# A change to a kernel

A Trainium2 kernel in Tile. Each change is traced through the code before it is run; then its result is given, and at the end why.

## The inputs

From the reference program:

~~~python
D_MODEL = 1024
BATCH = 1
SEQ = 128
DEPTH = 2
DEC_BATCH = 1
DEC_SEQ = 512
PAST_LEN = 128
GRID_W = 64
D_MIX = D_MODEL
A_HEADS = 4
A_QK = 64
A_V = 2 * A_QK
A_WIDTH = A_HEADS * A_V
B_HEADS = 4
B_DK = 64
B_DV = 64
B_WIDTH = B_HEADS * B_DV
B_QKV = B_HEADS * (2 * B_DK + B_DV)
C_HEADS = 4
C_DK = 64
C_DV = 64
C_KEYS = C_HEADS * C_DK
C_WIDTH = C_HEADS * C_DV
SHORT_CONV = 3
DELTA_CHUNK = 64
HGRN_CHUNK = 16
Q_BLOCK = 128
ROPE_BASE = 10000.0
D_FF = ((8 * D_MODEL // 3 + 255) // 256) * 256
ALPHA = (2 * DEPTH) ** 0.25
BETA_INIT = (8 * DEPTH) ** -0.25
LN_EPS = 1e-5
RMS_EPS = 1e-6
IN_SPLITS = (A_HEADS * 2 * A_QK, A_HEADS * 2 * A_QK, A_WIDTH,
             B_QKV, B_WIDTH, 2 * B_HEADS, 2 * B_HEADS,
             C_KEYS, 2 * C_KEYS, C_WIDTH, C_WIDTH)
D_IN = sum(IN_SPLITS)
kernel_name = 'hybrid_diff_delta_hgrn2_dit_step'
~~~

The reference program's inputs, by name, type and shape:

~~~text
x_prompt: float32 [1, 128, 1024]
x_sample: float32 [1, 512, 1024]
cache_attn_k: float32 [1, 2, 128, 4, 128]
cache_attn_v: float32 [1, 2, 128, 4, 128]
state_delta: float32 [1, 2, 2, 4, 64, 64]
state_hgrn: float32 [1, 2, 2, 4, 64, 64]
c: float32 [1, 1024]
c_ctx: float32 [1024]
w_mod: float32 [2, 1024, 6144]
b_mod: float32 [2, 6144]
w_in: float32 [2, 1024, 3856]
conv_w: float32 [2, 3, 768]
delta_a_log: float32 [2, 2, 4]
delta_dt_bias: float32 [2, 2, 4]
delta_norm: float32 [2, 64]
hgrn_lb: float32 [2, 2, 256]
hgrn_norm: float32 [2, 64]
diff_lambda: float32 [2, 4, 64]
diff_norm: float32 [2, 128]
w_out: float32 [2, 1024, 1024]
ln_g: float32 [2, 2, 1024]
ln_b: float32 [2, 2, 1024]
w_ffn_in: float32 [2, 1024, 5632]
w_ffn_out: float32 [2, 2816, 1024]
~~~

## The kernel

This version passes the check below. Parts that the changes do not touch are left out, as marked.

~~~python
import math
from contextlib import ExitStack
import numpy as np
import concourse.bass as bass
import concourse.tile as tile
from concourse import mybir
from concourse._compat import with_exitstack
F32 = mybir.dt.float32
F32R = mybir.dt.float32r
U8 = mybir.dt.uint8
AF = mybir.ActivationFunctionType
ALU = mybir.AluOpType
AX = mybir.AxisListType
PSUM = bass.MemoryType.PSUM
DRAM = bass.MemoryType.DRAM
P = 128
D = 1024
DEPTH = 2
NLAT = 512
NPRO = 128
NTOK = NLAT + NPRO
NT = NTOK // P
# ... lines 23 to 27 left out
HT = NTOK // 2
AH = 4
ALPHA = (2 * DEPTH) ** 0.25
LN_EPS = 1e-5
RMS_EPS = 1e-6
GRID_W = 64
C_AQ, C_AK, C_AV, C_BQKV, C_BG, C_CQ, C_CF, C_CI = 0, 512, 1024, 1536, 2304, 2576, 2832, 3344
NB = 272
# ... lines 36 to 42 stand in the diff
_CONST = {}
def _const_arrays():
    if _CONST:
        return _CONST["f"], _CONST["m"], _CONST["o"]
    r = np.arange(P)[:, None]
    t = np.arange(P)[None, :]
    same = (r // 64) == (t // 64)
    rc = r % 64
    tc = np.arange(64)[None, :]
    parts = {
        "ident": r == t,
        "sel": np.concatenate([r % 32 == 0, r % 32 == 1], 1),
        "bo": np.concatenate([r < 64, r >= 64], 1),
        "identc": rc == tc,
# ... lines 57 to 62 left out
        "mstr": np.concatenate([rc > tc, rc < tc], 1),
        "blk": (rc // 16) == (tc // 16),
        "tri": np.concatenate([((rc // 16) == (tc // 16)) & (rc > tc), ((rc // 16) == (tc // 16)) & (rc < tc)], 1),
        "eye": (r % 16) == np.arange(16)[None, :],
        "minc": np.concatenate([rc <= tc, rc >= tc], 1),
    }
    lv = []
    for b in (16, 32):
        blk = (rc // (2 * b)) == (tc // (2 * b))
        up_r, up_t = (rc // b) % 2, (tc // b) % 2
        lv += [blk & (up_r == 1) & (up_t == 0), blk & (up_r == 0) & (up_t == 1)]
    parts["lvl"] = np.concatenate(lv, 1)
    half, nf = 32, 16
# ... lines 76 to 78 left out
    pos = np.where((d < half)[:, None], (tok // GRID_W)[None, :], (tok % GRID_W)[None, :]).astype(np.float32)
    ang = pos * inv_freq[d % nf][:, None]
    sgn = np.where((d % half) < nf, -1.0, 1.0).astype(np.float32)[:, None]
    parts["cos"] = np.cos(ang)
    parts["sin"] = np.sin(ang) * sgn
    offs, cols, n = {}, [], 0
    for k, a in parts.items():
        a = np.ascontiguousarray(np.broadcast_to(a, (P, a.shape[1])).astype(np.float32))
# ... lines 87 to 93 stand in the diff
    return _CONST["f"], _CONST["m"], _CONST["o"]
@with_exitstack
def tile_trunk(
    ctx: ExitStack,
    tc: tile.TileContext,
    x_prompt, x_sample, cache_attn_k, cache_attn_v, state_delta, state_hgrn, c, c_ctx,
    w_mod, b_mod, w_in, conv_w, delta_a_log, delta_dt_bias, delta_norm, hgrn_lb, hgrn_norm,
    diff_lambda, diff_norm, w_out, ln_g, ln_b, w_ffn_in, w_ffn_out, constf, constm,
    y_prompt, y_sample, new_attn_k, new_attn_v, new_state_delta, new_state_hgrn,
):
# ... lines 104 to 106 left out
    cp = ctx.enter_context(tc.tile_pool(name="cp", bufs=1, side="left"))
    praw = ctx.enter_context(tc.tile_pool(name="praw", bufs=3, side="left"))
    phl = ctx.enter_context(tc.tile_pool(name="phl", bufs=4, side="left"))
    HL = {"seq": [(phl, "hl", 4)], "i": 0}
    dr = ctx.enter_context(tc.tile_pool(name="dr", bufs=1, space=DRAM))
    PS = {}
    psp = ctx.enter_context(tc.tile_pool(name="ps", bufs=1, space=PSUM))
# ... lines 114 to 120 left out
        PSQ["tiles"] = PSQ["pool"].__enter__()
# ... lines 122 to 127 left out
    def ps_next(cls, shape, name):
# ... lines 129 to 131 left out
        pair = t in ("Q", "R")
# ... lines 133 to 135 left out
        ps = (psp if t[0] == "P" else PSQ["tiles"]).tile(shape, F32, tag=f"ps_{t}", name=name)
# ... lines 137 to 139 left out
    def psS(cls, name):
        ps = ps_next(cls, [P, 512], name)
        return ps[:, 0, :] if len(ps.shape) == 3 else ps
    psum_banks(True)
    psum_phase(t=PP2 + RR, m=PP1, x=QQ)
    V, A, G, S = nc.vector, nc.scalar, nc.gpsimd, nc.sync
    def mm(out, lhsT, rhs, start=True, stop=True, **kw):
        nc.tensor.matmul(out, lhsT, rhs, start=start, stop=stop, **kw)
    def tt(eng, out, a, b, op):
        return eng.tensor_tensor(out, a, b, op)
    def bc(ap, axis, n):
        a = ap.unsqueeze(axis)
        sh = list(a.shape)
        sh[axis] = n
        return a.to_broadcast(sh)
    loaded = {}
    def load_consts(pool, first, last):
        names = list(offs)
        names = names[names.index(first):names.index(last) + 1]
        a, b = offs[first][0], offs[last][1]
        t = pool.tile([P, b - a], F32, tag=f"c_{first}", name=f"c_{first}")
# ... lines 161 to 163 left out
    def K(name):
        return loaded[name]
# ... lines 166 to 176 left out
    xT = xTp.tile([P, 2, KT, NTOK], F32R, name="xT0")
# ... lines 178 to 181 left out
    load_consts(cp, "ident", "identc")
    ident = K("ident")
    cm = cp.tile([P, KT, 32], F32, name="cm")
    G.memset(cm, 0.0)
    psc = psS("x", "ps_c")
    nc.tensor.transpose(psc[:, :2 * KT], crow, ident[:2 * KT, :2 * KT])
# ... lines 188 to 190 left out
    prow = cp.tile([NR, P], F32, tag="prow", name="prow")
# ... lines 192 to 196 left out
    pcol = cp.tile([P, NR], F32, name="pcol")
# ... lines 198 to 200 left out
    AFFINE = ((V, V), (G, G))
    SHARED = [(3, 3), 3]
    def raw_unit(src, kt, n):
        raw = praw.tile([P, 1024], F32, tag="raw", name="raw")
        rv = raw[:, :kt * n].rearrange("p (k n) -> p k n", k=kt)
        S.dma_start(rv, src)
# ... lines 207 to 213 left out
    def unit(src, kt, n):
        raw, _ = raw_unit(src, kt, n)
        seq = [x_ for x_ in HL["seq"] for _ in range(x_[2])]
        hp_, tag, n_ = seq[HL["i"] % len(seq)]
        hl = hp_.tile([P, 2, 1024], F32R, tag=tag, bufs=n_, name="hl")
        HL["i"] += 1
        with behind():
            A.copy(hl[:, 0, :kt * n], raw[:, :kt * n])
            tt(V, hl[:, 1, :kt * n], raw[:, :kt * n], hl[:, 0, :kt * n].bitcast(F32), ALU.subtract)
        return hl[:, :, :kt * n].rearrange("p x (k n) -> p x k n", k=kt)
    PASSES = ((0, 0), (0, 1), (1, 0))
    def gemm_Ts(us, xT, name):
        out = [[] for _ in us]
        for h in range(2):
            for j, u in enumerate(us):
                ps = psS("g", f"{name}_{j}_{h}")
                for k in range(KT):
                    for i, (wi, xi) in enumerate(PASSES):
                        mm(ps[:, :320], u[:, wi, k, :], xT[:, xi, k, h * 320:(h + 1) * 320],
# ... lines 233 to 237 left out
    def gemm_N(ps, n, aT, tau, units, first=True, last=True):
        tot = sum(len(ks) for _, ks in units)
        j = 0
        for u, ks in units:
            for i, k in enumerate(ks):
                for q, (wi, xi) in enumerate(PASSES):
                    mm(ps[:, :n], (aT(xi, k) if callable(aT) else aT[:, xi, k])[:, tau * P:(tau + 1) * P], u[:, wi, i, :],
# ... lines 245 to 250 left out
    def bg_units(l):
        return [(rowunit(w_in[l], k0, nk, C_BG, NB), list(range(k0, k0 + nk))) for k0, nk in ((0, 3), (3, 3), (6, 2))]
    xr = ip.tile([P, KT, NTOK], F32, name="xr")
# ... lines 254 to 260 left out
    def load_x(tau):
        xt = ip.tile([P, D], F32, tag="xt", bufs=5, name=f"xt{tau}")
        S.dma_start(xt, xin(0, tau))
        for ka in (0, 4):
            pv = psS("t", f"pti{tau}_{ka}").rearrange("p (b t) -> p b t", t=P)
            for k in range(4):
                nc.tensor.transpose(pv[:, k, :], xt[:, (ka + k) * P:(ka + k + 1) * P], ident)
            o = xr[:, ka:ka + 4, tau * P:(tau + 1) * P]
            if ka:
                V.tensor_copy(o, pv)
            else:
                A.copy(o, pv)
    def piece():
        g, i, pc = pieces.pop(0)
        ps = psS("m", f"psm0_{i}_{g}")
        for k in range(KT):
            mm(ps[32 * (k % 4):32 * (k % 4) + 32, :256], cm[:, k, :], pc[:, k, :], start=(k < 4), stop=(k >= 4))
        ms = ip.tile([P, 256], F32, tag="msi", bufs=2, name=f"msi{g}_{i}")
        V.tensor_copy(ms, ps[:, :256])
        pq = psS("x", f"pmc{g}_{i}")
        for hf in range(2):
            mm(pq[:, 2 * hf:2 * hf + 2], ms[:, hf * P:(hf + 1) * P], K("sel"))
        ks = slice(2 * g, 2 * g + 2)
        V.scalar_tensor_tensor(mcol[:, i, ks], pq[:, :4].rearrange("p (h j) -> p h j", j=2), float(i),
                               bc(bcol[:, i, ks], 2, 2), ALU.add, ALU.add)
        if i == 0:
            for k in range(2 * g, 2 * g + 2):
                for j, cs in enumerate((slice(0, NLAT), slice(NLAT, NTOK))):
# ... lines 289 to 294 left out
    ps0 = psS("x", "ps_par")
    nc.tensor.transpose(ps0[:, :NR], prow, ident[:NR, :NR])
# ... lines 297 to 303 left out
    load_x(4)
    bgu = None
    for g in range(1, 4):
        load_piece(g, 1)
        piece()
        load_piece(g, 0)
# ... lines 310 to 319 stand in the diff
    lbs = cp.tile([P, 2, 2], F32, name="lbs")
    tt(V, lbm, lbx[:, :, 0, :], lbx[:, :, 1, :], ALU.max)
    for l in range(DEPTH):
        tt(V, lbe[:, :, l, :], lbx[:, :, l, :], lbm, ALU.subtract)
    A.activation(lbe, lbe, AF.Exp)
    tt(V, lbs, lbe[:, :, 0, :], lbe[:, :, 1, :], ALU.add)
# ... lines 326 to 328 left out
    lbv = cp.tile([P, DEPTH, 2, 2], F32, name="lbv")
    lbi = cp.tile([P, DEPTH, 2, 2], F32, name="lbi")
# ... lines 331 to 335 left out
    onesj = cp.tile([P, 2, 32], F32, tag="prow", name="onesj")
# ... lines 337 to 339 left out
    nhalf = cp.tile([P, 8], F32, name="nhalf")
    G.memset(nhalf, -0.5)
    prm = []
    for l in range(DEPTH):
        d = {}
        lam_init = 0.8 - 0.6 * math.exp(-0.3 * l)
        dl = cp.tile([P, 2, 2, 64], F32, tag="dl", name=f"dl{l}")
        S.dma_start(dl.rearrange("p a b d -> p (a b d)"),
                    diff_lambda[l].rearrange("f d -> (f d)").partition_broadcast(P))
        pr = cp.tile([P, 2, 64], F32, tag="dlp", name=f"dlp{l}")
        tt(V, pr, dl[:, :, 0, :], dl[:, :, 1, :], ALU.mult)
        sm = cp.tile([P, 2], F32, tag="dls", name=f"dls{l}")
        V.tensor_reduce(sm, pr, axis=AX.X, op=ALU.add)
        A.activation(sm, sm, AF.Exp)
        d["nlam"] = cp.tile([P, 1], F32, name=f"nlam{l}")
        tt(V, d["nlam"], sm[:, 1:2], sm[:, 0:1], ALU.subtract)
        V.tensor_scalar_add(d["nlam"], d["nlam"], -lam_init)
        d["dn"] = cp.tile([P, P], F32, name=f"dn{l}")
        S.dma_start(d["dn"], diff_norm[l].partition_broadcast(P))
        V.tensor_scalar_mul(d["dn"], d["dn"], 1.0 - lam_init)
        for nm, src in (("bn", delta_norm), ("cn", hgrn_norm)):
            d[nm] = cp.tile([P, 64], F32, name=f"{nm}{l}")
            S.dma_start(d[nm], src[l].partition_broadcast(P))
        ga = cp.tile([P, 2, 2, 4], F32, tag="ga", name=f"ga{l}")
# ... lines 364 to 367 left out
        d["ea"] = cp.tile([P, 2, 2, 2], F32, name=f"ea{l}")
        d["dt"] = cp.tile([P, 2, 2, 2], F32, name=f"dt{l}")
        for nm, i in (("ea", 0), ("dt", 1)):
            V.tensor_copy(d[nm], ga[:, i].rearrange("p d (a e) -> p e d a", e=2))
# ... lines 372 to 375 left out
    xs2 = [dr.tile([NTOK, D], F32, name=f"xf_{l}") for l in range(DEPTH - 1)]
    osc = [dr.tile([NTOK, 256], F32, name=f"osc{l}") for l in range(DEPTH)]
    gsc = [dr.tile([NTOK, 512], F32, name=f"gsc{l}") for l in range(DEPTH)]
    vsc = [dr.tile([NTOK, 512], F32, name=f"vsc{l}") for l in range(DEPTH)]
    cqs = [dr.tile([256, NTOK], F32, name=f"cqs{l}") for l in range(DEPTH)]
    cfs = [dr.tile([512, NTOK], F32, name=f"cfs{l}") for l in range(DEPTH)]
    cis = [dr.tile([NTOK, 256], F32, name=f"cis{l}") for l in range(DEPTH)]
    qksc = [dr.tile([2, AH, P, NTOK], F32, name=f"qksc{l}") for l in range(DEPTH)]
    qkhi = [dr.tile([2, AH, P, NLAT], F32, name=f"qkhi{l}") for l in range(DEPTH)]
    bm = cp.tile([P, 256], F32, name="mbias")
    G.memset(bm, 0.0)
    QR = [slice(j, j + 97, 32) for j in range(2)]
    def modulation(l, vecs):
        for i in vecs:
# ... lines 390 to 392 left out
            ps = psS("m", f"psm{l}_{i}")
            for k in range(KT):
                raw, _ = raw_unit(w_mod[l][k * P:(k + 1) * P, i * D:(i + 1) * D].unsqueeze(1), 1, D)
                for g in range(4):
                    mm(ps[32 * g:32 * g + 32, :256], cm[:, k, :], raw[:, g * 256:(g + 1) * 256],
# ... lines 398 to 400 left out
            ms = cp.tile([P, 256], F32, tag="ms", name=f"ms{l}_{i}")
# ... lines 402 to 405 left out
    def rowload(pool, src, tag, t=None):
        if t is None:
            t = pool.tile([P, D], F32, tag=tag, bufs=1, name=tag)
        S.dma_start(t, src.partition_broadcast(P))
# ... lines 410 to 412 left out
    def to_T(src, xT, tau, name, groups=((0, 4), (4, 8)), k0=0, cls="t"):
        for ka, kb in groups:
            nk = kb - ka
            pv = psS(cls, f"{name}_{ka}")[:, :nk * P].rearrange("p (b t) -> p b t", t=P)
            for k in range(nk):
                nc.tensor.transpose(pv[:, k, :], src[:, (ka + k - k0) * P:(ka + k + 1 - k0) * P], ident)
            hi = xT[:, 0, ka:kb, tau * P:(tau + 1) * P]
            last = [A.copy(hi, pv),
                    tt(V, xT[:, 1, ka:kb, tau * P:(tau + 1) * P], pv, hi.bitcast(F32), ALU.subtract)]
        return last
    def affine(l, si, mi, ln, pool, tag, bufs):
# ... lines 424 to 426 left out
        for j in range(2):
            for k, src in enumerate((rows[0][j], rows[1][j], ln_g[ln], ln_b[ln])):
                S.dma_start(v[16 * j:16 * j + 16, k], src if k < 2 else src.rearrange("(q n) -> q n", n=64))
# ... lines 430 to 436 left out
    def affine_rows(pool, l, si, mi, pre=None):
        return [[rowload(pool, modvec(l, i, j), f"{nm}{j}", pre and pre[2 * j + k])
                 for k, (i, nm) in enumerate(((si, "sc"), (mi, "sh")))] for j in range(2)]
    def ln_next(pool, r, st, mv, rs, rows, xT, tau, name, into=None):
# ... lines 441 to 444 left out
        if tau < (SHARED[0][CUR[0]] if name[0] == "a" else SHARED[1]):
# ... lines 446 to 448 left out
            for hf in range(2):
                cs = slice(hf * 512, hf * 512 + 512)
# ... lines 451 to 458 left out
    def ln_rest(r, mv, rs, g, b, dst):
        eng = AFFINE
        V.scalar_tensor_tensor(rs[:, :, 1], mv[:, :, 0], -1.0, rs[:, :, 0], ALU.mult, ALU.mult)
        for tau in range(NT):
            A.activation(r[tau], r[tau], AF.Identity, scale=rs[:, tau, 0:1], bias=rs[:, tau, 1:2])
            em, ea = eng[tau % len(eng)]
# ... lines 465 to 467 left out
    def ln_last(r, st, mv, rs, g, b, tau, dst):
# ... lines 469 to 472 left out
        if n < D:
            V.scalar_tensor_tensor(rs[:, tau, 1:2], mv[:, tau, 0:1], -1.0, rs[:, tau, 0:1], ALU.mult, ALU.mult)
            A.activation(r[:, n:], r[:, n:], AF.Identity, scale=rs[:, tau, 0:1], bias=rs[:, tau, 1:2])
            tt(G, r[:, n:], r[:, n:], g[:, n:], ALU.mult)
            tt(G, r[:, n:], r[:, n:], b[:, n:], ALU.add)
            S.dma_start(dst[:, n:], r[:, n:])
# ... lines 479 to 557 stand in the diff
        kn = key_T(taus[0])
        for i, tau in enumerate(taus):
            x, nxt = X[tau], key_T(taus[i + 1]) if i + 1 < len(taus) else None
            ps = psS("h", f"pha{l}_{tau}")
            pa = ps[:, :256].rearrange("p (h v) -> p h v", v=64)
            for h in range(4):
# ... lines 564 to 570 stand in the diff
        sq = pool.tile([P, 4, 64], F32, tag="hn_sq", bufs=2 if gcol else 1, name=f"sq{name}")
        tt(G, sq, o, o, ALU.mult)
        ss = pool.tile([P, 4], F32, tag="hn_ss", bufs=2, name=f"ss{name}")
        V.tensor_reduce(ss, sq, axis=AX.X, op=ALU.add)
        V.tensor_scalar(ss, ss, 1.0 / 64, RMS_EPS, ALU.mult, ALU.add)
        tt(G, ss, ss, nhalf[:, 0:4], ALU.pow)
        gt = pool.tile([P, 4, 64], F32, tag="hn_g", bufs=2 if gcol else 1, name=f"g{name}")
        S.dma_start(gt.rearrange("p h d -> p (h d)"), gsc[l][tau * P:(tau + 1) * P, gcol:gcol + 256])
# ... lines 579 to 585 stand in the diff
            S.dma_start(Sst[0 if d == 0 else LT - 1][64 * d:64 * d + 64],
                        state_hgrn[0, l, d].rearrange("h k v -> k h v"))
        def out(tau):
            Q, _, _, aT, v = st[tau]
            ps = psS("h", f"pho{l}_{tau}")
# ... lines 591 to 597 stand in the diff
            ready.append((head_norm_out(l, tau, o, 256, hp, f"h{l}_{tau}"), tau))
            turn(HKEEP[l])
        def turn(keep):
# ... lines 601 to 607 stand in the diff
        yield
        for i in range(LT - 1):
            for d in range(2):
                a = i if d == 0 else LT - 1 - i
                b = a + 1 if d == 0 else a - 1
                ds_ = slice(64 * d, 64 * d + 64)
                tt(V, Sst[b][ds_], Sst[a][ds_], bc(st[a][1][ds_], 2, 64), ALU.mult)
                tt(V, Sst[b][ds_], Sst[b][ds_], st[a][2][ds_], ALU.add)
        for tau in range(LT):
            out(tau)
            yield
        turn(0)
    def delta_prep_g(l, bb, dp):
        R = {}
# ... lines 622 to 628 left out
        tt(V, g, bb[:, :, 1, :], bc(prm[l]["dt"].rearrange("p e d a -> p (e d a)"), 1, NT), ALU.add)
# ... lines 630 to 632 left out
        A.activation(t1, t1, AF.Ln, bias=1.0)
        V.tensor_scalar_max(g, g, 0.0)
        tt(V, g, g, t1, ALU.add)
        tt(V, g, g, bc(prm[l]["ea"].rearrange("p e d a -> p (e d a)"), 1, NT), ALU.mult)
        R["g"] = g
        ps = psS("d1", f"pdc{l}")
        pc = ps[:, :4 * NT * 8].rearrange("p (k t j) -> p k t j", k=4, t=NT)
        g5 = g.rearrange("p t (e d a) -> p t e d a", e=2, d=2)
        for k, mats in enumerate((("le", "ge"), ("gt", "lt"))):
            for d in range(2):
                for e in range(2):
                    mm(pc[:, k].rearrange("p t (e d a) -> p t e d a", e=2, d=2)[:, :, e, d, :],
                       K(mats[d]), g5[:, :, e, d, :])
        for k in range(2):
            mm(pc[:, 2 + k], K(f"ch{k}"), g)
# ... lines 648 to 655 left out
    def delta_prep_n(l, cv, R, dp):
        ps = psS("d1", f"pds{l}")
        for tau in range(NT):
            tsl = slice(tau * P, (tau + 1) * P)
            sq = dp.tile([P, 4, P], F32, tag="t2k", bufs=6, name=f"dsq{l}_{tau}")
            A.activation(sq, cv[:, 0:4, tsl], AF.Square)
            for j in range(4):
                mm(ps[:, tau * 8 + 2 * j:tau * 8 + 2 * j + 2], sq[:, j, :], K("bo"))
# ... lines 664 to 671 left out
        A.activation(rn, rt, AF.Exp, scale=-0.5)
# ... lines 673 to 694 left out
    def delta_local(l, taus, cv, R, dp, st, done):
        T = {tau: {} for tau in taus}
        nu = 8 * len(taus)
        def t2k(name, tau):
            return dp.tile([P, 2, 2, 2, 64], F32, tag="t2k", bufs=6, name=f"{name}{l}_{tau}")
        def per_chunk(out, lhs, rhs):
            for j in range(8):
                for c_ in range(2):
                    cs = slice(64 * c_, 64 * c_ + 64)
                    mm(out[cs, j, :], lhs(j)[cs], rhs(j)[cs])
# ... lines 705 to 708 left out
        V.tensor_copy(WA, bc(K("eye"), 1, nu))
        def local(tau, Lc):
            x = T[tau]
            n_ = f"{l}_{tau}"
            gt_ = R["g"][:, tau].rearrange("p (e d a) -> p e d a", e=2, d=2)
            expo = []
            for nm, msk, mats in (("E", "mstr", ("le", "ge")), ("F", "minc", ("gt", "lt"))):
                gm = t2k("gm" + nm, tau)
                mk = K(msk).rearrange("p (d s) -> p d s", d=2)
                for e in range(2):
                    tt(G, gm[:, e], bc(mk, 2, 2), bc(gt_[:, e], 3, 64), ALU.mult)
                ps = psS("d1", f"pd{nm}{n_}")
                pv = ps.rearrange("p (e d x) -> p e d x", e=2, d=2)
                for d in range(2):
                    mm(pv[:, :, d, :], K(mats[d]), gm[:, :, d].rearrange("p e a s -> p e (a s)"))
                y = t2k("x" + nm, tau)
# ... lines 725 to 727 left out
            ps = psB("d2", f"pdkq{n_}")
            pv = ps[:, :, :256].rearrange("p e (a x s) -> p e a x s", a=2, x=2)
            for c_ in range(2):
                csl = slice(tau * P + 64 * c_, tau * P + 64 * c_ + 64)
                for a in range(2):
                    for e in range(2):
                        es = slice(64 * e, 64 * e + 64)
                        mm(pv[64 * c_:64 * c_ + 64, e, a], cv[es, 2 + a, csl], cv[es, a:a + 3:2, csl])
            tt(G, flat(E), flat(E), bc(R["sM"][:, tau], 2, 64), ALU.mult)
            M = st["u"][:, tau]
            mi = K("minc").rearrange("p (d s) -> p d s", d=2)
            AT = st["AT"]
            for e in range(2):
                tt(V, M[:, e], bc(pv[:, e, :, 1, :], 1, 2), E[:, e], ALU.mult)
                tt(G, ET[:, e], ET[:, e], bc(mi, 2, 2), ALU.mult)
                tt(V, AT[:, tau, e], bc(pv[:, e, :, 0, :], 1, 2), ET[:, e], ALU.mult)
            x["M"] = M
            i = taus.index(tau)
            L, Tm = scratch(tau), dp.tile([P, 2, 2, 64], F32, tag="dTm", bufs=1, name=f"dTm{l}_{tau}")
            for dst, d in ((Tm, 1), (L[:, :, 0], 0)):
                tri = K("tri")[:, 64 * d:64 * d + 64].unsqueeze(1).unsqueeze(1).to_broadcast([P, 2, 2, 64])
# ... lines 749 to 751 left out
            V.tensor_reduce(Lc[:, 8 * i:8 * i + 8], flat(L).rearrange("p j (b s) -> p j s b", s=16),
                            axis=AX.X, op=ALU.add)
        lv = K("lvl").rearrange("p (b d s) -> p b d s", b=2, d=2)
        for tau in taus:
# ... lines 756 to 758 left out
        for i in range(1, 15):
# ... lines 760 to 763 left out
            tt(V, rv, rv, bc(LcA[:, :, i], 2, i + 1), ALU.mult)
            tt(V, wv, wv, rv, ALU.subtract)
        for k in range(0, len(taus), 2):
            yield from delta_solve(l, taus[k:k + 2], taus, T, WA, cv, R, dp, st, t2k, per_chunk, scratch, lv)
            done.update(taus[k:k + 2])
    def delta_solve(l, taus, order, T, W, cv, R, dp, st, t2k, per_chunk, scratch, lv):
        for tau in taus:
            x = T[tau]
            i = order.index(tau)
            mb, M = t2k("mb", tau), x["M"]
            for e in range(2):
                tt(G, mb[:, e], M[:, e], bc(lv[:, 0], 2, 2), ALU.mult)
                tt(G, M[:, e], M[:, e], bc(lv[:, 1], 2, 2), ALU.mult)
            x["mb"] = [mb, M]
            W6, WT = scratch(tau), t2k("WT", tau)
            tt(V, flat(W6).rearrange("p j (b s) -> p j b s", s=16), bc(W[:, 8 * i:8 * i + 8], 2, 4),
               bc(K("blk").rearrange("p (b s) -> p b s", s=16), 1, 8), ALU.mult)
            V.transpose(flat1(WT), flat1(W6))
            x["X"], x["Z"] = (WT, W6), (W6, WT)
# ... lines 783 to 785 left out
        for b in range(2):
            for tau in taus:
                x = T[tau]
                ps = psS("d1", f"pdy{b}{l}_{tau}")
                pv = ps.rearrange("p (j s) -> p j s", s=64)
# ... lines 791 to 808 left out
        for tau in taus:
            x = T[tau]
            n_ = f"{l}_{tau}"
            X = of(x["X"])
# ... lines 813 to 816 left out
            kn = st["kn"]
# ... lines 818 to 820 left out
            kb, vb = t2k("kb", tau), t2k("vb", tau)
# ... lines 822 to 826 left out
            pv = ps.rearrange("p (j s) -> p j s", s=64)
# ... lines 828 to 840 left out
        ps = psB("dc", f"pdc{name}")
# ... lines 842 to 855 left out
        for d, (tau, c_, cs) in enumerate(where):
            eb = R["ebl"][cs, tau].rearrange("p (e d a) -> p e d a", e=2, d=2)[:, :, d, :]
            tt(G, kd[cs], st["kn"][cs, tau], bc(eb, 3, 64), ALU.mult)
        for d, (tau, c_, cs) in enumerate(where):
# ... lines 860 to 864 left out
        for d, (tau, c_, cs) in enumerate(where):
# ... lines 866 to 873 left out
    def delta_out(l, tau, cv, R, st, Sn, dp):
        n_ = f"{l}_{tau}"
        psv = psS("d1", f"pdav{n_}")
        pv = psv[:, :256].rearrange("p (e a s) -> p e a s", e=2, a=2)
# ... lines 878 to 885 left out
        ps = psB("d2", f"pdqs{n_}")
        pq = ps[:, :, :256].rearrange("p e (d a v) -> p e d a v", d=2, a=2)
        for c_ in range(2):
# ... lines 889 to 953 left out
        A.activation(junk, o, AF.Square, accum_out=sm[:, 0:1])
# ... lines 955 to 965 left out
    def softmax_pair(l, views, nk, ap_, name):
        nm = ap_.tile([P, 2], F32, tag="anm", bufs=4, name=f"anm{name}")
# ... lines 968 to 983 left out
    def attn_load_qk(l, h, cls):
# ... lines 985 to 1006 left out
        ps = psS(cls, f"pack{l}_{h}")
# ... lines 1008 to 1013 left out
        for m in range(2):
            for i in range(2):
                src = ps[hv[i], (i ^ m) * P:((i ^ m) + 1) * P]
# ... lines 1017 to 1020 left out
    def attn_load(l, h, ap_):
        n_ = f"{l}_{h}"
        qd, kd, kl, qp, kp = early_qk.pop((l, h), None) or attn_load_qk(l, h, "pt")
        vf = ap_.tile([P, NT + 1, P], F32, tag="avf", bufs=2, name=f"avf{n_}")
        hs = slice(h * P, (h + 1) * P)
# ... lines 1026 to 1028 left out
    def attention(l, h, ap_, got):
        n_ = f"{l}_{h}"
        qd, kd, kl, qp, kp, vf = got.pop(h)
        for qt in range(LT):
# ... lines 1033 to 1044 left out
            po = psS("po", f"pao{nn}")
# ... lines 1046 to 1059 left out
        ps = psB("as", f"pas{nn}")
# ... lines 1061 to 1064 left out
        ps = psS("pt", f"pat{nn}")
# ... lines 1066 to 1068 left out
        po = psS("po", f"pao{nn}")
# ... lines 1070 to 1073 left out
    def evac(z, ps, func, scale=1.0):
        for hf in range(2):
            A.activation(halves(z)[:, hf], ps[hf], func, scale=scale)
    def gate_out(l, src, nrm, tau, gcol, wp):
        gt = wp.tile([P, 4, 64], F32, tag="gt", bufs=1, name=f"gt{l}_{tau}_{gcol}")
        out = [A.activation(gt.rearrange("p h d -> p (h d)"), src, AF.Silu),
               tt(G, gt, gt, bc(nrm, 1, 4), ALU.mult)]
        S.dma_start(gsc[l][tau * P:(tau + 1) * P, gcol:gcol + 256], gt.rearrange("p h d -> p (h d)"))
        return out
    def proj_B(l, i, xT, cv, wp):
        ps = gemm_T(colunit(w_in[l], C_BQKV + i * P), xT, f"pbq{l}_{i}")
# ... lines 1085 to 1087 left out
        A.copy(cb[:, 1:321], ps[0])
        A.copy(cb[:, 321:513], ps[1][:, :192])
        A.copy(cb[:, 515:643], ps[1][:, 192:])
# ... lines 1091 to 1098 left out
    def proj_bg(l, us, xT, bb, wp):
        for tau in range(NT):
            ps = psS("n", f"pbg{l}_{tau}")
# ... lines 1102 to 1106 left out
    def proj_C(l, xT, wp):
        W = w_in[l]
        for i in range(4):
            ps = gemm_T(colunit(W, C_CF + i * P), xT, f"pcf{l}_{i}")
            d_, a_ = i // 2, i % 2
            z = wp.tile([P, NTOK], F32, tag="cb", bufs=2, name=f"cf{l}_{i}")
# ... lines 1113 to 1117 left out
        for tau in range(NT):
            ps = psS("n", f"pci{l}_{tau}")
            gemm_N(ps, 512, xT, tau, us)
            z = wp.tile([P, 256], F32, tag="ca", bufs=2, name=f"ci{l}_{tau}")
            A.copy(z, ps[:, :256])
# ... lines 1123 to 1126 left out
        for i in range(2):
            ps = gemm_T(colunit(W, C_CQ + i * P), xT, f"pcq{l}_{i}")
            z = wp.tile([P, NTOK], F32, tag="cb", bufs=2, name=f"cq{l}_{i}")
            evac(z, ps, AF.Silu)
            S.dma_start(cqs[l][i * P:(i + 1) * P, :], z)
            yield
    def proj_A(l, xT, wp):
        W = w_in[l]
        cosT, sinT = K("cos"), K("sin")
        swap = list(range(16, 32)) + list(range(16))
        for h in range(AH):
            for qk, c0, sc in ((0, C_AQ, 0.125), (1, C_AK, 1.0)):
                ps = gemm_T(colunit(W, c0 + h * P), xT, f"paq{l}_{h}_{qk}")
                z = wp.tile([P, NTOK], F32, tag="cb", bufs=2, name=f"az{l}_{h}_{qk}")
# ... lines 1141 to 1147 left out
                A.copy(zh, z[:, :NLAT])
# ... lines 1149 to 1153 left out
        for tau in range(NT):
            ps = psS("n", f"pav{l}_{tau}")
            gemm_N(ps, 512, xT, tau, us)
            avt = wp.tile([P, 512], F32, tag="ca", bufs=2, name=f"avt{l}_{tau}")
            A.copy(avt, ps)
# ... lines 1159 to 1162 left out
    def run(*gens):
        gens = list(gens)
        while gens:
            for g in list(gens):
# ... lines 1167 to 1173 left out
    for l in range(DEPTH):
# ... lines 1175 to 1178 left out
        cv = dp.tile([P, 6, NTOK], F32, name=f"cv{l}")
        bb = cp.tile([P, NT, 2, 8], F32, tag="bb", name=f"bb{l}")
        st_ = {
# ... lines 1182 to 1184 left out
            "kn": dp.tile([P, NT, 2, 2, 64], F32, name=f"dkn{l}"),
# ... lines 1186 to 1190 left out
        R = delta_prep_g(l, bb, dp)
# ... lines 1192 to 1201 left out
        def proj_rest():
# ... lines 1203 to 1205 left out
            yield from proj_A(l, xT, dp)
            yield from proj_C(l, xT, dp)
        def attn():
            got = {0: attn_load(l, 0, tp)}
            for h in range(AH):
                yield from attention(l, h, tp, got)
            flush(l, 0)
        def mods():
            yield from modulation(l, (3, 4, 2))
            yield
            affine(l, 4, 3, (l, 0), praw, "raw", 3)
            yield
            if l + 1 < DEPTH:
                yield from modulation(l + 1, (1,))
        def mods_late():
            yield from modulation(l, (5,))
            if l + 1 < DEPTH:
                yield from modulation(l + 1, (0,))
        held = {}
        def after_proj(rest):
            nonlocal tp
            close(xTc)
            held["T"], tp = pool(f"T{l}", sA)
            XT[0] = None
            held["f5"] = tp.tile([P, 4, NTOK], F32, name=f"hf{l}")
            for d in range(2):
                S.dma_start(held["f5"][64 * d:64 * d + 64],
                            cfs[l][d * 256:(d + 1) * 256, :].rearrange("(h j) t -> j h t", j=64))
            psum_phase(d1=["P2"], m=["P2b"], d2_dc_as=["Q", "R"], pt_po=PP1)
            return [(attn(), TURNS[l][5]), (wait(), 1, open_h)]
        def wait():
            for _ in range(TURNS[l][6]):
# ... lines 1238 to 1243 left out
        def delta_T():
            on = xT[:, 1, 2:4, :].bitcast(F32).rearrange("p k t -> p (k t)").rearrange("p (t c) -> p t c", c=256)
            S.dma_start(on, osc[l].rearrange("(t p) c -> p t c", p=P))
            yield
            for tau in range(NT):
                to_T(on[:, tau], xT, tau, f"ptd{l}_{tau}", ((4, 6),), 4, "h")
                yield
        def open_h(rest):
            nonlocal xT, xTc
            close(ec)
            close(dc)
# ... lines 1255 to 1268 stand in the diff
        loc, chn = delta(l, cv, R, st_, db, da)
        run((loc, TURNS[l][0], after_delta), (chn, TURNS[l][1], after_delta), (proj_rest(), TURNS[l][2], after_proj))
        close(held["T"])
        close(held["H"])
        psum_banks(True)
        psum_phase(n=QQ + RR + PP1[:1], m=PP1[1:], t=PP2)
        rc, rp = pool(f"R{l}", "right")
        r = [rp.tile([P, D], F32, name=f"r{l}_{tau}") for tau in range(NT)]
        st = [rp.tile([P, 2, 6], F32, name=f"st{l}_{tau}") for tau in range(NT)]
# ... lines 1278 to 1281 left out
        hx, hxp = pool(f"hx{l}", "left")
# ... lines 1283 to 1289 left out
        pre = [lp.tile([P, D], F32, tag=t_, name=f"{t_}{l}") for t_ in ("sc0", "sh0", "sc1", "sh1")]
        gm = [lp.tile([P, D], F32, name=f"gm{l}_{j}") for j in range(2)]
        def residual(ps, gate, x, rt, nh, stt):
            cs = slice(nh * 512, (nh + 1) * 512)
# ... lines 1294 to 1297 left out
        def ffn_T(src, tau, name):
            n0 = max(0, min(P, HT - tau * P))
            a, b = tau * P + n0 - HT, tau * P + P - HT
            for ka in (0, 4):
                pv = psS("t", f"{name}_{ka}").rearrange("p (b t) -> p b t", t=P)
                for k in range(4):
                    nc.tensor.transpose(pv[:, k, :], src[:, (ka + k) * P:(ka + k + 1) * P], ident)
                if n0 < P and ka == 0:
                    last = [A.copy(fA[:, :, a:b], pv[:, :, n0:])]
                n = P if ka else n0
                if n:
                    hi = xT[:, 0, ka:ka + 4, tau * P:tau * P + n]
                    last = [A.copy(hi, pv[:, :, :n]),
                            tt(V, xT[:, 1, ka:ka + 4, tau * P:tau * P + n], pv[:, :, :n], hi.bitcast(F32), ALU.subtract)]
                if n0 < P and ka:
                    last[1] = tt(V, fS[:, :, a:b], fA[:, :, a:b], pv[:, :, n0:], ALU.add)
            return last
        def ffn_sums(a, b):
# ... lines 1316 to 1318 left out
            def two(src, hi, lo):
                A.copy(hi, src)
                tt(V, lo, src, hi.bitcast(F32), ALU.subtract)
# ... lines 1322 to 1334 left out
        for tau in range(1, NT):
# ... lines 1336 to 1340 left out
        pss = [psS("n", f"pop{l}_0_{tau}") for tau in range(NT)]
        us0 = [(rowunit(w_out[l], 2 * i, 2, 0, 512), [2 * i, 2 * i + 1]) for i in (2, 3, 0, 1)]
        for tau in range(NT):
            gemm_N(pss[tau], 512, xT, tau, us0[:2], last=False)
        for tau in range(NT):
# ... lines 1346 to 1350 left out
        def in_two(raw, n, tile_):
            with behind():
                A.copy(tile_[:, 0, :n], raw)
# ... lines 1354 to 1365 left out
        for tau in range(NT):
            for _ in range(2):
                next(late_m, 0)
            ps = psS("n", f"pop{l}_1_{tau}")
# ... lines 1370 to 1379 left out
        ha = fp.tile([P, 2, 4, NTOK], F32R, name=f"ha{l}")
# ... lines 1381 to 1386 left out
        def prod(ps, w, k0, x, start=True):
            for k in range(4):
                for i, (wi, xi) in enumerate(PASSES):
                    mm(ps[:, :HT], w[:, wi, (k0 + k) * P:(k0 + k + 1) * P], XQ[x](xi, k),
                       start=(start and k == 0 and i == 0), stop=(k == 3 and i == 2), skip_group_check=not start)
        part_a = {}
        def pair_a(f):
# ... lines 1394 to 1396 left out
            a_ = psS("g", f"pfa{l}_{f}")
# ... lines 1398 to 1400 left out
            else:
                s1 = fp.tile([P, HT], F32, tag="s1", bufs=2, name=f"s1_{l}_{f}")
                sg = fp.tile([P, NTOK], F32, tag="sg", bufs=2, name=f"sg{l}_{f}")
            A.copy(s1, a_[:, :HT])
# ... lines 1405 to 1407 left out
        def pair_b(f, kh):
# ... lines 1409 to 1422 left out
            c_ = psS("g", f"pfc{l}_{f}")
            prod(c_, w_t12, 0, "s1")
            b_ = psS("g", f"pfb{l}_{f}")
# ... lines 1426 to 1428 left out
            up = fp.tile([P, HT], F32, tag="up", bufs=1, name=f"up_{l}_{f}")
            tt(V, u2, b_[:, :HT], s1, ALU.add)
            tt(V, u4, c_[:, :HT], u2, ALU.add)
            d_ = psS("g", f"pfd{l}_{f}")
            prod(d_, w_u, 0, "s3")
            tt(V, u4, d_[:, :HT], u4, ALU.add)
            prod(c_, w_u, 4, "s4", start=False)
            tt(V, up, c_[:, :HT], u2, ALU.add)
            def out(hf, other):
                cs = slice(hf * HT, hf * HT + HT)
                tt(V, sg[:, cs], sg[:, cs], other, ALU.mult)
                A.copy(h_(0, kh)[:, cs], sg[:, cs])
                return tt(V, h_(1, kh)[:, cs], sg[:, cs], h_(0, kh)[:, cs].bitcast(F32), ALU.subtract)
            out(0, up)
# ... lines 1443 to 1545 left out
~~~

## The check

Each version is built for the chip and then run in the instruction-level simulator with its race detector on. The run must end, and the outputs must be finite and agree with the reference within bounds. A version can fail by a data race, a semaphore race, a deadlock, NaN or inf, wrong values, a read of memory that it has not written, or a refusal by the build. The simulator fills memory that was never written with NaN and refuses most reads of bytes that still belong to an earlier tile. Tile gives a tile its slot at its first write; tiles of one tag take their slots in the order in which the code first writes them, while other ready work may be reordered; a deadlock over slots is found when the kernel is built.

## Change 1, to the kernel above

~~~diff
--- before.py
+++ after.py
@@ -36,7 +36,6 @@
 AHEAD = 4
 FF_PARTS = ((0, 4), (4, 8), (8, 12), (12, 16), (16, 18), (18, 22))
 TURNS = ((2, 2, 1, 2, 1, 1, 4), (2, 2, 1, 2, 1, 1, 4))
-NQ2 = (3, 2)
 LATE = (2, 2)
 HKEEP = (1, 0)
 PRE = (1, 1)
@@ -87,7 +86,10 @@
         offs[k] = (n, n + a.shape[1])
         n += a.shape[1]
         cols.append(a)
-    m = [((rc // (2 * b)) == (tc // (2 * b))) & ((rc // b) != (tc // b)) for b in (1, 2, 4, 8, 16, 32)]
+    m = []
+    for b in (1, 2, 4, 8, 16, 32):
+        blk = (rc // (2 * b)) == (tc // (2 * b))
+        m += [blk & (rc // b < tc // b), blk & (rc // b > tc // b)]
     _CONST["f"] = np.concatenate(cols, 1)
     _CONST["m"] = np.concatenate(m, 1).astype(np.float32)
     _CONST["o"] = offs
@@ -310,10 +312,12 @@
         piece()
     piece()
     close(ic)
-    hmask = cp.tile([P, 6 * 64], U8, name="hmask")
-    hmf = cp.tile([P, 6 * 64], F32, tag="dl", name="hmf")
-    S.dma_start(hmf, constm)
-    V.tensor_copy(hmask, hmf)
+    hmask = cp.tile([P, 12 * 64], U8, name="hmask")
+    for i in range(3):
+        cs_ = slice(256 * i, 256 * i + 256)
+        hmf = cp.tile([P, 256], F32, tag="dl", name=f"hmf{i}")
+        S.dma_start(hmf, constm[:, cs_])
+        V.tensor_copy(hmask[:, cs_], hmf)
     lbx = pcol[:, 36:44].rearrange("p (d l b) -> p d l b", d=2, l=DEPTH)
     lbm = cp.tile([P, 2, 2], F32, name="lbm")
     lbe = cp.tile([P, 2, DEPTH, 2], F32, name="lbe")
@@ -479,79 +483,85 @@
         V.scalar_tensor_tensor(r[:, :n], r[:, :n], mv[:, tau, 0:1], g[:, :n], ALU.subtract, ALU.mult)
         V.scalar_tensor_tensor(r[:, :n], r[:, :n], rs[:, tau, 0:1], b[:, :n], ALU.mult, ALU.add)
         S.dma_start(dst[:, :n], r[:, :n])
-    def hgrn_local(l, taus, hp, st, hqm, f5):
+    def hgrn_local(l, taus, hp, st, f5):
         X = {}
-        q5 = hp.tile([P, 4, NTOK], F32, name=f"hq{l}")
+        x5 = hp.tile([P, 4, NTOK], F32, name=f"hx{l}")
+        y5 = hp.tile([P, 4, NTOK], F32, name=f"hy{l}")
         v5 = hp.tile([P, NT, 256], F32, name=f"hv{l}")
-        for d in range(2):
-            ds_ = slice(64 * d, 64 * d + 64)
-            S.dma_start(q5[ds_], cqs[l].rearrange("(h j) t -> j h t", j=64))
+        LO, HI = slice(0, 64), slice(64, 128)
+        for sl, t5 in ((LO, x5), (HI, y5)):
+            S.dma_start(t5[sl], cqs[l].rearrange("(h j) t -> j h t", j=64))
         S.dma_start(v5, cis[l].rearrange("(t p) c -> p t c", p=P))
         for tau in taus:
             tsl = slice(tau * P, (tau + 1) * P)
             n_ = f"{l}_{tau}"
-            q, f, v = q5[:, :, tsl], f5[:, :, tsl], v5[:, tau]
-            Kr = hp.tile([P, 4, P], F32, tag="hK", bufs=NT, name=f"hK{n_}")
+            x, y, f, v = x5[:, :, tsl], y5[:, :, tsl], f5[:, :, tsl], v5[:, tau]
             T = hp.tile([P, 4, P], F32, tag="hT", bufs=NT, name=f"hT{n_}")
             aD = hp.tile([P, 4, 64], F32, tag="haD", bufs=NT, name=f"haD{n_}")
-            X[tau] = dict(q=q, f=f, v=v, Q=q, K=Kr, T=T, aD=aD, Tv=f, To=0)
-        def diag(x, rhs, nm):
-            ps = psS("h", nm)
+            X[tau] = dict(x=x, y=y, f=f, v=v, kq=((y[LO], x[LO]), (x[HI], y[HI])), T=T, aD=aD, Tv=f, To=0)
+        def chunks():
+            for h in range(4):
+                for d in range(2):
+                    for c_ in range(2):
+                        yield h, d, c_, slice(64 * c_, 64 * c_ + 64)
+        for tau in taus:
+            x = X[tau]
+            f, (kf, qf), (kb, qb) = x["f"], *x["kq"]
+            for k, sl in ((kf, LO), (kb, HI)):
+                V.tensor_scalar(k, f[sl], -1.0, 1.0, ALU.mult, ALU.add)
+            ps = psS("h", f"ph0_{l}_{tau}")
             pv = ps[:, :256].rearrange("p (h t) -> p h t", t=64)
             for h in range(4):
                 for c_ in range(2):
                     cs = slice(64 * c_, 64 * c_ + 64)
-                    mm(pv[cs, h, :], x["K"][:, h, cs], rhs[:, h, cs])
-            return pv
-        for tau in taus:
-            x = X[tau]
-            V.tensor_scalar(x["K"], x["f"], -1.0, 1.0, ALU.mult, ALU.add)
-            tt(V, x["aD"], diag(x, x["q"], f"ph0_{l}_{tau}"), bc(K("identc"), 1, 4), ALU.mult)
-            tt(G, x["Q"], x["q"], x["f"], ALU.mult)
+                    for d, (k, q) in enumerate(x["kq"]):
+                        mm(pv[cs, h, :], k[:, h, cs], q[:, h, cs], start=(d == 0), stop=(d == 1))
+            tt(V, x["aD"], pv, bc(K("identc"), 1, 4), ALU.mult)
+            for q, sl in ((qf, LO), (qb, HI)):
+                tt(G, q, q, f[sl], ALU.mult)
         yield
         for i, n in enumerate((1, 2, 4, 8, 16, 32, 64)):
             nb = P // (2 * n)
             for tau in taus:
                 x = X[tau]
-                Q, Kr, T, Tv = x["Q"], x["K"], x["T"], x["Tv"]
-                def half(ap, d, u):
-                    return ap[64 * d:64 * d + 64].rearrange("p h (b u n) -> p h b u n", u=2, n=n)[:, :, :, u, :]
+                T, Tv = x["T"], x["Tv"]
+                ps = psS("h", f"ph{n}_{l}_{tau}")
                 if n < 64:
-                    Qm = hqm[i][tau % len(hqm[i])]
+                    pv = ps.rearrange("p (d h t) -> p d h t", d=2, t=64)
+                    for h, d, c_, cs in chunks():
+                        k, q = x["kq"][d]
+                        mm(pv[cs, d, h, :], k[:, h, cs], q[:, h, cs])
                     for d in range(2):
-                        A.copy(half(Qm, d, 1 - d), half(Q, d, 1 - d))
-                    V.copy_predicated(x["aD"], bc(hmask[:, i * 64:(i + 1) * 64], 1, 4),
-                                      diag(x, Qm, f"ph{n}_{l}_{tau}"))
+                        V.copy_predicated(x["aD"], bc(hmask[:, (2 * i + d) * 64:(2 * i + d + 1) * 64], 1, 4), pv[:, d])
                 else:
                     aT = x["f"]
                     x["aT"] = aT
-                    ps = psS("h", f"ph{n}_{l}_{tau}")
                     po = ps[:, :256].rearrange("p (h t) -> p h t", t=64)
                     for h in range(4):
                         for c_ in range(2):
                             cs, co = slice(64 * c_, 64 * c_ + 64), slice(64 - 64 * c_, 128 - 64 * c_)
-                            mm(po[cs, h, :], Kr[cs, h, cs], Q[cs, h, co])
+                            k, q = x["kq"][c_]
+                            mm(po[cs, h, :], k[:, h, cs], q[:, h, co])
                     for c_ in range(2):
                         cs, co = slice(64 * c_, 64 * c_ + 64), slice(64 - 64 * c_, 128 - 64 * c_)
                         A.copy(aT[cs, :, cs], x["aD"][cs])
                         A.copy(aT[cs, :, co], po[cs])
-                for d in range(2):
-                    up, lo = 1 - d, d
-                    def tb(u):
-                        y = Tv[64 * d:64 * d + 64].rearrange("p h (b u) -> p h b u", u=2)[:, :, :, u]
-                        return y.unsqueeze(3).to_broadcast([64, 4, nb, n])
-                    tt(V, half(Q, d, up), half(Q, d, up), tb(lo), ALU.mult)
-                    tt(G, half(Kr, d, lo), half(Kr, d, lo), tb(up), ALU.mult)
+                Tp = Tv.rearrange("p h (b u) -> p h b u", u=2)
+                def scaled(eng, ap, u):
+                    y = ap.rearrange("p h (b u n) -> p h b u n", u=2, n=n)[:, :, :, u, :]
+                    tt(eng, y, y, Tp[:, :, :, 1 - u].unsqueeze(3).to_broadcast([P, 4, nb, n]), ALU.mult)
+                scaled(V, x["x"], 1)
+                scaled(G, x["y"], 0)
                 Tn = T[:, :, x["To"]:x["To"] + nb]
-                Tp = Tv.rearrange("p h (b u) -> p h b u", u=2)
                 tt(G, Tn, Tp[:, :, :, 0], Tp[:, :, :, 1], ALU.mult)
                 x["Tv"], x["To"] = Tn, x["To"] + nb
             yield
         def key_T(tau):
             ps = psS("h", f"phk{l}_{tau}")
             pk = ps.rearrange("p (j t) -> p j t", t=P)
-            for h in range(4):
-                nc.tensor.transpose(pk[:, h, :], X[tau]["K"][:, h, :], ident)
+            for d, sl in enumerate((LO, HI)):
+                for h in range(4):
+                    nc.tensor.transpose(pk[:, h, sl], X[tau]["kq"][d][0][:, h, :], ident[sl, sl])
             kn = hp.tile([P, 4, P], F32, tag="hkn", bufs=2, name=f"hkn{l}_{tau}")
             A.copy(kn, pk)
             return kn
@@ -564,7 +574,7 @@
                 mm(pa[:, h, :], kn[:, h, :], x["v"][:, h * 64:h * 64 + 64])
             Ab = x["T"][:, :, 0:64]
             A.copy(Ab, pa)
-            st[tau] = (x["Q"], x["Tv"][:, :, 0], Ab, x["aT"], x["v"])
+            st[tau] = ([q for _, q in x["kq"]], x["Tv"][:, :, 0], Ab, x["aT"], x["v"])
             kn = nxt
         yield
     def head_norm_out(l, tau, o, gcol, pool, name):
@@ -579,7 +589,7 @@
         tt(V, o, o, bc(ss, 2, 64), ALU.mult)
         tt(G, o, o, gt, ALU.mult)
         return o.rearrange("p h d -> p (h d)")
-    def hgrn(l, hp, hqm, xT, f5):
+    def hgrn(l, hp, xT, f5):
         ready = []
         st, Sst = {}, [hp.tile([P, 4, 64], F32, name=f"hS{l}_{t}") for t in range(LT)]
         for d in range(2):
@@ -591,7 +601,8 @@
             for h in range(4):
                 hs = slice(h * 64, h * 64 + 64)
                 if tau < LT:
-                    mm(ps[:, hs], Q[:, h, :], Sst[tau][:, h, :], start=True, stop=False)
+                    for d in range(2):
+                        mm(ps[:, hs], Q[d][:, h, :], Sst[tau][64 * d:64 * d + 64, h, :], start=(d == 0), stop=False)
                 mm(ps[:, hs], aT[:, h, :], v[:, hs], start=(tau == LT), stop=True)
             o = hp.tile([P, 4, 64], F32, tag="ho", bufs=3, name=f"ho{l}_{tau}")
             A.copy(o.rearrange("p h d -> p (h d)"), ps[:, :256])
@@ -601,7 +612,7 @@
             while len(ready) > keep:
                 o, tau = ready.pop(0)
                 to_T(o, xT, tau, f"pth{l}_{tau}", ((6, 8),), 6, "h")
-        yield from hgrn_local(l, list(range(NT)), hp, st, hqm, f5)
+        yield from hgrn_local(l, list(range(NT)), hp, st, f5)
         for d in range(2):
             S.dma_start(new_state_hgrn[0, l, d].rearrange("h k v -> k h v"), st[LT][2][64 * d:64 * d + 64])
         out(LT)
@@ -1255,14 +1266,9 @@
             xTc, xTp = pool(f"xT_{l + 1}", sB)
             xT = XT[0] = xTp.tile([P, 2, KT, NTOK], F32R, name=f"xT{l + 1}")
             held["H"], hp = pool(f"H{l}", sB)
-            hqm = [[hp.tile([P, 4, P], F32, name=f"hqm{l}_{i}_{j}") for j in range(2 if i < NQ2[l] else 1)]
-                   for i in range(6)]
-            for t_ in hqm:
-                for q_ in t_:
-                    G.memset(q_, 0.0)
             psum_banks(True)
             psum_phase(**{"as": ["Q"], "m": ["R1"], "h": PP2 + ["R2"], "pt_po": PP1})
-            return [(mods(), TURNS[l][3]), (hgrn(l, hp, hqm, xT, held["f5"]), TURNS[l][4]), (delta_T(), 1)]
+            return [(mods(), TURNS[l][3]), (hgrn(l, hp, xT, held["f5"]), TURNS[l][4]), (delta_T(), 1)]
         tp, over = None, []
         psum_banks(False)
         psum_phase(g_n=PP1, d1=PP2, d2=["Q"], dc=["R"])
~~~

### Trace

1. The hunks in order.
- `NQ2` is removed; it only sized `hqm`.
- `m` grows from 6 to 12 masks of 64 columns, so `constm` is [128, 768].
- `hmask` becomes [P, 768] U8, filled through three [P, 256] tiles of tag `dl`.
- `hgrn_local`: `q5` and tag `hK` give way to `x5` and `y5`. The 128-row matmuls become 64-row matmuls on partitions 0-63 and 64-127, all into `psS("h", ...)`. `scaled` replaces `half` and `tb`.
- `key_T`: eight [64, 128] transposes replace four [128, 128] ones.
- `st[tau]` carries a list of two q views.
- `hgrn` loses `hqm`; `out` splits the state matmul by `d`.
- `open_h` drops the `hqm` tiles and their memsets.

2. Masks. Mask `2i` is true where the row block lies below the column block, and mask `2i+1` where it lies above. Rows are keys and columns are queries, so `d=0` takes earlier keys and `d=1` later keys. The slice `(2 * i + d) * 64` runs from 0:64 (i=0, d=0) through 448:512 (i=3, d=1) to 704:768 (i=5, d=1), inside 768.

3. Mask load. Trips cover 0:256, 256:512 and 512:768. Tag `dl` has one slot, since `cp` has `bufs=1`. Can the slot deadlock? Each `hmf` is read only by the `V.tensor_copy` right after its DMA, so the slot passes hmf0, hmf1, hmf2, dl0, dl1 in code order. The slot shrinks from 1536 to 1024 bytes, and `hmask` grows by 384. The declaration of `constm` is in lines left out.

4. First writers. The DMAs fill `x5[LO]` and `y5[HI]` with q. With `kq=((y[LO], x[LO]), (x[HI], y[HI]))`, the keys are `y[LO]` and `x[HI]`. `V.tensor_scalar(k, f[sl], -1.0, 1.0, ...)` writes them per `tau`, before the level-0 matmuls. Five trips cover tokens 0:640. The full-height reads in `scaled` come later and meet written bytes. `tt(G, q, q, f[sl], ...)` has both inputs on the same start partition, 0 or 64.

5. `scaled` against the old lines. `x` at u=1 times `Tp[..., 0]`: the low half is forward q (up=1, tb(0)), the high half is backward k (lo=1, tb(0)). `y` at u=0 times `Tp[..., 1]`: forward k (lo=0, tb(1)) and backward q (up=0, tb(1)). All four match. At n=64 `aT = x["f"]` overwrites `f`, but `Tv` left `f` after n=1. Space: `x5` plus `y5` is 20480 bytes, as `q5` plus five `hK` were, and `hqm` is gone.

6. Level-0 matmuls. `mm(pv[cs, h, :], k[:, h, cs], q[:, h, cs], start=(d == 0), stop=(d == 1))`. Trip h=0, c_=0: d=0 reads `y[0:64]` and `x[0:64]`, and writes PSUM partitions 0-63, columns 0:64. d=1 reads `x[64:128]` and `y[64:128]`, and adds onto the same partitions and columns. The last trip, h=3, c_=1, does likewise at partitions 64-127, columns 192:256. Are the written-bits safe? Each group's two matmuls are adjacent, so no other `start` clears the bank between them; the sum equals the old 128-row contraction.

7. Are those two matmuls ordered? The operands' start partition sets the row tile, so d=0 is row tile 0 and d=1 is row tile 64. `psS` hands out 512 fp32 columns, one 2 KiB bank. The Trainium skill, "PSUM — Partial Sum Buffer", says different row tiles cannot access one bank at the same time and software must synchronize them. It records two such writes into one bank and quadrant raising the collision error. The Trainium skill, "TensorE: Matmul & The Clock Gate", says matmuls start and end in program order, yet those in distinct row groups run concurrently, starting about 4 ns apart. Tile gives two TensorE instructions queue order only, which does not suffice across row tiles. No line sits between d=0 and d=1. This is an unguarded bank conflict in quadrants 0-1, on the first pair of tau=0, layer 0.

8. Comparison with the code being replaced. Old `diag` used 128 rows, a single row tile. `per_chunk` and the old n=64 loop do alternate row tiles, but row tile 0 writes `out[0:64]` and row tile 64 writes `out[64:128]`, different quadrants. In `delta_local`, where both row tiles `es` write the same partitions, `pv[..., e, a]` indexes the leading axis of a `psB` pair tile by `e`. The new code has the same quadrant and the same bank.

9. Levels n=1..32. `pv = ps.rearrange("p (d h t) -> p d h t", d=2, t=64)` fills all 512 columns of one bank. Order for h=0: (d0,c0) row 0 into partitions 0-63, columns 0:64; (d0,c1) row 0 into 64-127; (d1,c0) row 64 into 0-63, columns 256:320; (d1,c1) row 64 into 64-127. The first and third share bank and quadrants from different row tiles, with one matmul between them. Disjoint columns do not separate them, because the unit is bank by quadrant. The values themselves hold: on masked entries q and k are scaled within their own blocks, and each direction has its own product and its own mask, so the zeroed `Qm` is no longer needed.

10. n=64. `k, q = x["kq"][c_]` gives `y[LO]`, `x[LO]` into `po[0:64]` and `x[HI]`, `y[HI]` into `po[64:128]`. The row tiles land in different quadrants, so this loop is clean.

11. `key_T`. `transpose(pk[:, h, sl], X[tau]["kq"][d][0][:, h, :], ident[sl, sl])` takes [64, 128] to [128, 64], with the identity on the input's start partition. d=0, h=3 writes columns 384:448 from row tile 0. The next instruction, d=1, h=0, writes columns 64:128 from row tile 64, on all 128 partitions of the same bank. The hazard of step 7 recurs. Coverage of `pk` is complete before `A.copy(kn, pk)`.

12. `out`. For tau below LT: `Q[0]` with `Sst[0:64]` starts, `Q[1]` with `Sst[64:128]` adds, then the 128-row `aT` matmul stops the group. Start partitions match in each. The first two are again adjacent, on different row tiles, into the same 64 columns of all four quadrants. At tau=LT only the `aT` matmul runs.

13. Removed block. The `hqm` memsets and the `A.copy(half(...))` lines go. Their waits ordered ScalarE after the q scaling and TensorE after ScalarE. TensorE now reads `x5` and `y5` directly, and Tile tracks those cross-engine accesses. None of the removed waits stood between two matmuls.

14. Weighing. Shapes, first writes, accumulation flags, slots and arithmetic close in steps 2 to 6, 9 and 10, so G, F and D are unlikely. The open fault is the pair of row tiles writing one bank and quadrant. It is likely present on every schedule, since Tile gives the two matmuls of a pair queue order only and no wait. It is met first at `ph0_0_0` (step 7), then in steps 9, 11 and 12. Whether the builder would refuse such a group earlier, the Trainium skill does not say. The forecast is a PSUM bank conflict reported as a data race.

Verdict before the run: it fails with a data race (chance of passing: 17 in 100).

### Result

The version failed with a data race.

~~~text
PsumBankConflict: PSUM bank conflict (core 0): PE WRITE(ph0_0_0_4295) and the earlier PE WRITE(ph0_0_0_4295) both use PSUM bank 0, partitions 0-31, and nothing orders them: the earlier instruction is PE instruction #2361 and engine PE is only synchronized with PE instructions through #2360. PSUM collision: two Tensor Engine matmuls from different row tiles (stationary operands at SBUF partitions 0 and 64, tiling mode 64x64) write the same PSUM bank quadrant (partitions 0-63 and 0-63) without ordering. The PE array runs different row tiles of one tiling mode concurrently; on trn2 this is NRT error 1004 (PSUM_COLLISION) at 4 or more fp32 columns per matmul and silently wrong sums at 1-2 columns.
Prior Instruction I-4296 :  PE Matmult wait:S[DMAHW5_49]>=352 out=[dt.float32@ph0_0_0_4295_set:[[512, 64], [1, 64]]] in=[dt.float32@hx0_4277_set:[[2560, 64], [1, 64]], dt.float32@hy0_4278_set:[[2560, 64], [1, 64]]] start_tensor_calc=True stop_tensor_calc=False tile_size=(64, 64) tile_position=(0, 0) 
Current Instruction I-4297 :  PE Matmult wait:S[DMAHW6_49]>=352 out=[dt.float32@ph0_0_0_4295_set:[[512, 64], [1, 64]]] in=[dt.float32@hy0_4278_set+163840:[[2560, 64], [1, 64]], dt.float32@hx0_4277_set+163840:[[2560, 64], [1, 64]]] start_tensor_calc=False stop_tensor_calc=True tile_size=(64, 64) tile_position=(64, 0) 
~~~

## Trying a fix

Step 7 found this fault: I-4296 (tile_position (0, 0)) and I-4297 ((64, 0)) both write ph0_0_0, bank 0, with PE synchronized only through #2360. Steps 9, 11 and 12 name the same slip; each needs one row tile per quadrant, separate banks, or a wait or an explicit drain between the two.

~~~diff
--- before.py
+++ after.py
@@ -500,9 +500,4 @@
             aD = hp.tile([P, 4, 64], F32, tag="haD", bufs=NT, name=f"haD{n_}")
             X[tau] = dict(x=x, y=y, f=f, v=v, kq=((y[LO], x[LO]), (x[HI], y[HI])), T=T, aD=aD, Tv=f, To=0)
-        def chunks():
-            for h in range(4):
-                for d in range(2):
-                    for c_ in range(2):
-                        yield h, d, c_, slice(64 * c_, 64 * c_ + 64)
         for tau in taus:
             x = X[tau]
@@ -515,6 +510,5 @@
                 for c_ in range(2):
                     cs = slice(64 * c_, 64 * c_ + 64)
-                    for d, (k, q) in enumerate(x["kq"]):
-                        mm(pv[cs, h, :], k[:, h, cs], q[:, h, cs], start=(d == 0), stop=(d == 1))
+                    mm(pv[cs, h, :], x["x"][:, h, cs], x["y"][:, h, cs])
             tt(V, x["aD"], pv, bc(K("identc"), 1, 4), ALU.mult)
             for q, sl in ((qf, LO), (qb, HI)):
@@ -526,13 +520,15 @@
                 x = X[tau]
                 T, Tv = x["T"], x["Tv"]
-                ps = psS("h", f"ph{n}_{l}_{tau}")
                 if n < 64:
-                    pv = ps.rearrange("p (d h t) -> p d h t", d=2, t=64)
-                    for h, d, c_, cs in chunks():
-                        k, q = x["kq"][d]
-                        mm(pv[cs, d, h, :], k[:, h, cs], q[:, h, cs])
-                    for d in range(2):
-                        V.copy_predicated(x["aD"], bc(hmask[:, (2 * i + d) * 64:(2 * i + d + 1) * 64], 1, 4), pv[:, d])
+                    for d, (k, q) in enumerate(x["kq"]):
+                        ps = psS("h", f"ph{n}_{d}_{l}_{tau}")
+                        pv = ps[:, :256].rearrange("p (h t) -> p h t", t=64)
+                        for h in range(4):
+                            for c_ in range(2):
+                                cs = slice(64 * c_, 64 * c_ + 64)
+                                mm(pv[cs, h, :], k[:, h, cs], q[:, h, cs])
+                        V.copy_predicated(x["aD"], bc(hmask[:, (2 * i + d) * 64:(2 * i + d + 1) * 64], 1, 4), pv)
                 else:
+                    ps = psS("h", f"ph{n}_{l}_{tau}")
                     aT = x["f"]
                     x["aT"] = aT
@@ -560,7 +556,7 @@
             ps = psS("h", f"phk{l}_{tau}")
             pk = ps.rearrange("p (j t) -> p j t", t=P)
-            for d, sl in enumerate((LO, HI)):
+            for nm, sl in (("y", LO), ("x", HI)):
                 for h in range(4):
-                    nc.tensor.transpose(pk[:, h, sl], X[tau]["kq"][d][0][:, h, :], ident[sl, sl])
+                    mm(pk[:, h, sl], X[tau][nm][:, h, :], ident[:, sl])
             kn = hp.tile([P, 4, P], F32, tag="hkn", bufs=2, name=f"hkn{l}_{tau}")
             A.copy(kn, pk)
@@ -575,5 +571,6 @@
             Ab = x["T"][:, :, 0:64]
             A.copy(Ab, pa)
-            st[tau] = ([q for _, q in x["kq"]], x["Tv"][:, :, 0], Ab, x["aT"], x["v"])
+            A.copy(x["x"][HI], x["y"][HI])
+            st[tau] = (x["x"], x["Tv"][:, :, 0], Ab, x["aT"], x["v"])
             kn = nxt
         yield
@@ -602,6 +599,5 @@
                 hs = slice(h * 64, h * 64 + 64)
                 if tau < LT:
-                    for d in range(2):
-                        mm(ps[:, hs], Q[d][:, h, :], Sst[tau][64 * d:64 * d + 64, h, :], start=(d == 0), stop=False)
+                    mm(ps[:, hs], Q[:, h, :], Sst[tau][:, h, :], start=True, stop=False)
                 mm(ps[:, hs], aT[:, h, :], v[:, hs], start=(tau == LT), stop=True)
             o = hp.tile([P, 4, 64], F32, tag="ho", bufs=3, name=f"ho{l}_{tau}")
~~~

Level 0 contracts 128 rows, valid because only the diagonal survives `identc`. Levels 1 to 32 give each direction its own `psS` tile, read before a later tile takes that bank. `key_T` selects columns through `ident`, and backward q replaces the dead keys in `x[HI]` before `out`. No SBUF is added. The risks are the left-out bank rotation and the rounding of identity matmuls; they weigh less than the direct cure. Chance of passing: 83 in 100.

The patched version passed the check.

The run confirms that the patched version passes the check as a whole, not on a chip; no hunk was tested alone. The patch cures the fault. It keeps `x5`, `y5`, the twelve masks and the removal of `hqm`. It gives up the 64-row form at level 0, in `key_T` and in the state matmul, and a tau's two directions no longer share a bank at levels 1 to 32. That the two directions' tiles at levels 1 to 32 lie in different banks, or wait for one another on a shared one, rests on the left-out body of `ps_next`.

## Why change 1 failed

The deciding rule: different row tiles of one tiling mode may not write one bank and quadrant without synchronization. The message states it, and the Trainium skill, "PSUM — Partial Sum Buffer", agrees: error 1004 from 4 fp32 columns, so with 64 columns a chip would be harmed too. Before the change, `diag` was safe because `x["K"][:, h, cs]` spans 128 partitions, a single row tile.

The trace in hindsight. Step 7 decided it, and step 10 holds as well: the patched version keeps the n=64 loop with the same operands and passes. The result settles step 14's doubt: the build accepted the group and the simulator's detector stopped it. The further conflicts of steps 9, 11 and 12 were not reached in the failing run, and the patched version has none of them. The last sentence of step 13 is too wide: before each level's `diag(x, Qm, ...)` TensorE waited for the `A.copy` into `Qm`, and that wait stood between matmuls of two `diag` calls. No removed wait stood inside one call, so the cause is unchanged. Step 3 rested on the left-out declaration of `constm`, step 8 on `psB`, and step 7's one-bank size partly on the left-out body of `ps_next`.

To carry over. When a matmul or transpose is split into parts on different row tiles, such as halves starting at partitions 0 and 64, list the PSUM bank and quadrants that each part writes. Parts of one tiling mode that share both need a wait for the earlier one's completion or an explicit drain, different banks or quadrants, or a return to one row tile, as with full-height instructions; disjoint columns and queue order do not separate them.
